# Recurrent and retention mixing block with Strassen-style FFN and embedding gate

A Trainium2 kernel in Tile, and a series of changes to it. Each change is traced through the code, then its result is given.

The kernel processes a long sequence and eight short ones in two halves, keeping activations in 68 shared SBUF rows and eight PSUM banks handed out by `new` and `ps_new`. Most weights stream through three `raw` slots and are split into `whi` and `wlo`; each product with a weight is formed by three F32R matmuls of high and low parts. Most vector, scalar and gpsimd work is written as generator jobs which `tick` advances after blocks of matmuls, and `get` or `need` drives a job to its end when its value is wanted. `late(rb)` polls the normalisation row made by `stat`, so a `get` that enters it needs `rb` to be done already. Tile adds the semaphores between accesses of the same tile in the order in which the code issues them.

## The inputs

The reference program's inputs, by name, type and shape:

~~~text
x_prompt: float32 [1, 1024, 1024]
x_sample: float32 [8, 8, 1024]
p_prompt: float32 [1, 1, 1024, 256]
p_sample: float32 [1, 8, 8, 256]
state_lru_conv: float32 [1, 8, 3, 1024]
state_lru_h: float32 [1, 8, 1024]
state_ret: float32 [1, 8, 8, 64, 128]
state_ffn_conv: float32 [1, 8, 2, 6144]
g_mix: float32 [1, 1024]
w_in: float32 [1, 1024, 7168]
w_lru_conv: float32 [1, 4, 1024]
b_lru_conv: float32 [1, 1024]
w_r: float32 [1, 16, 64, 64]
b_r: float32 [1, 1024]
w_i: float32 [1, 16, 64, 64]
b_i: float32 [1, 1024]
lru_lambda: float32 [1, 1024]
w_lru_out: float32 [1, 1024, 1024]
gn_g: float32 [1, 1024]
gn_b: float32 [1, 1024]
w_ret_out: float32 [1, 1024, 1024]
w_o: float32 [1, 1024, 1024]
g_ffn: float32 [1, 1024]
w_up: float32 [1, 1024, 6144]
w_ffn_conv: float32 [1, 3, 6144]
b_ffn_conv: float32 [1, 6144]
w_down: float32 [1, 3072, 1024]
w_ple: float32 [1, 256, 1024]
g_ple: float32 [1, 1024]
w_ple_gate: float32 [1, 1024, 1024]
g_final: float32 [1024]
~~~

## The kernel

This version passes the check below. Parts that the changes do not touch are left out, as marked.

~~~python
from collections import deque
from contextlib import ExitStack
import numpy as np
import concourse.bass as bass
import concourse.tile as tile
from concourse import mybir
F32 = mybir.dt.float32
F32R = mybir.dt.float32r
AF = mybir.ActivationFunctionType
ALU = mybir.AluOpType
EPS = 1e-6
SEQ, NSEQ, LSEQ = 1024, 8, 8
HALF = SEQ // 2
PAST = 8192
HEADS = 8
FF = 24
GRP = 4
RING = 3
RAW = 3
WIDE = 16
NROW = 68
LEAD_A, LEAD_B = 2, 4
def columns(items):
    off, where = 0, {}
    for name, n in items:
        where[name] = off
        off += n
    return where, off
VEC, NVEC = columns((
# ... lines 30 to 32 left out
CST, NCST = columns((
# ... lines 34 to 36 left out
def paired(a, b, lead):
    o = [(a, m) for m in range(lead)]
    for m in range(8):
        o.append((b, m))
        if m + lead < 8:
            o.append((a, m + lead))
    return o
PRODUCTS = {
# ... lines 45 to 47 left out
SUMS = ("s1", "s2", "s3", "s4")
CHUNK = 4
PLAIN = 4
# ... lines 51 to 65 left out
PLAN, DOWNS = ffn_plan()
# ... lines 67 to 88 left out
ORDER = slot_order(0) + slot_order(1)
NU = len(ORDER)
PACKED = [(n, i) for n, c in (("lx", 8), ("q", 4), ("k", 4), ("v", 8), ("lg", 8), ("ga", 8), ("ya", 8), ("rg", 8), ("gb", 8), ("yb", 8), ("wo", 8)) for i in range(c)]
PACKED += [("up", s * FF + f) for f in range(FF) for s in range(2)]
PACKED += [(n, i) for n, c in (("down", FF), ("ple", 2), ("gate", 8)) for i in range(c)]
WHERE = {w: i for i, w in enumerate(PACKED)}
def log_gamma():
    return np.log1p(-(2.0 ** (-5.0 - np.arange(HEADS))))
class Half:
    def __init__(self, hf):
        self.hf = hf
        self.T = HALF if hf == 0 else HALF + NSEQ * LSEQ
        self.G = 1 if hf == 0 else 2
        self.n = self.T // self.G
        self.chunks = [(c * 128, 128) for c in range(4)] + ([(512, 64)] if hf else [])
        self.groups = [slice(g * self.n, (g + 1) * self.n) for g in range(self.G)]
class Job:
    def __init__(self, owner, gen, delay, rate):
        self.owner, self.gen, self.rate, self.wait = owner, gen, rate, delay
        self.done, self.val = False, None
    def step(self):
        try:
            self.wait += next(self.gen) or 1
        except StopIteration as e:
            self.done, self.val = True, e.value
    def tick(self):
        self.wait -= self.rate
        while not self.done and self.wait <= 0:
            self.step()
    def get(self):
        while not self.done:
            self.step()
        return self.val
def value(x):
    return x.get() if isinstance(x, Job) else x
class Trunk:
    def __init__(self, ctx, tc, io):
        self.tc, self.nc, self.io = tc, tc.nc, io
        const = ctx.enter_context(tc.tile_pool(name="const", bufs=1))
        rowp = ctx.enter_context(tc.tile_pool(name="rows", bufs=1))
        psp = ctx.enter_context(tc.tile_pool(name="ps", bufs=1, space=bass.MemoryType.PSUM))
        def ct(shape, name, dt=F32):
            return const.tile(shape, dt, name=name)
        self.vec = ct([128, NVEC], "vec")
        self.cst = ct([128, NCST], "cst")
        self.ones = ct([128, 128], "ones", F32R)
        self.warm = ct([128, 128], "warm")
        self.spn = ct([128, 8], "spn")
        self.spp = ct([128, 8], "spp")
        self.stl = ct([128, 8, 27], "stl")
        self.sth = ct([128, 8, 9], "sth")
        self.stf = ct([128, 48, 18], "stf")
        self.sS = ct([128, 8, 128], "sS")
        self.small = [ct([128, 8], f"small{i}") for i in range(6)]
        self.rstd = ct([128, 2, 5], "rstd")
        self.msq = ct([128, 5], "msq")
        self.bst = ct([128, 8, 6], "bst")
        self.bag = ct([128, 8, 2], "bag")
        self.hst = ct([128, 8], "hst")
        self.hrs = ct([128, 8], "hrs")
        self.hnb = ct([128, 8], "hnb")
        self.raw = [ct([128, 8, 128], f"raw{i}") for i in range(RAW)]
        self.whi = [ct([128, 8, 128], f"whi{i}", F32R) for i in range(RING)]
        self.wlo = [ct([128, 8, 128], f"wlo{i}", F32R) for i in range(RING)]
        self.rowp = rowp
        self.banks = deque(psp.tile([128, 512], F32, name=f"bank{i}") for i in range(8))
# ... lines 155 to 160 left out
        dram = ctx.enter_context(tc.tile_pool(name="sums", bufs=1, space=bass.MemoryType.DRAM))
        self.sums = [dram.tile([128, CHUNK, len(SUMS), 512], F32, name=f"sums{i}") for i in range(FF // CHUNK)]
        self.embed = [dram.tile([128, 8, 576], F32, name=f"embed{i}") for i in range(2)]
        self.phase = ""
        self.low, self.forced = {}, {}
    def new(self, n=None, dt=F32, wide=False):
        if n is not None:
            return [self.new(dt=dt, wide=wide) for _ in range(n)]
        for _ in range(400):
            if self.wide or (self.free and not wide):
                break
            self.tick()
        i = (self.wide if wide or not self.free else self.free).popleft()
        self.low[self.phase] = min(self.low.get(self.phase, NROW), len(self.free) + len(self.wide))
        t = self.rowp.tile([128, 604 if i < WIDE else 576], dt, tag=f"row{i}", name=f"row{i}")
        self.held[id(t)] = (i, t)
        return t
    def rel(self, *rs):
        for r in rs:
            r = value(r)
            if isinstance(r, (list, tuple)):
                self.rel(*r)
            else:
                i = self.held.pop(id(r))[0]
                (self.wide if i < WIDE else self.free).append(i)
    def ps_new(self, n):
        for _ in range(400):
            if len(self.banks) >= n:
                break
            self.tick()
        return [self.banks.popleft() for _ in range(n)]
    def ps_rel(self, ps):
        self.banks.extend(ps)
    def v(self, name, m):
        c = VEC[name] + m
        return self.vec[:, c:c + 1]
    def c(self, name, w, off=0, p=128):
        c = CST[name] + off
        return self.cst[0:p, c:c + w]
    def tick(self):
        for j in list(self.jobs):
            j.tick()
        self.jobs = [j for j in self.jobs if not j.done]
    def start(self, gen, delay=0, rate=1.0):
        j = Job(self, gen, delay, rate)
        if delay <= 0:
            j.step()
        self.jobs.append(j)
        return j
    def need(self, j):
        if isinstance(j, Job) and not j.done:
            k = (self.phase, j.gen.__name__)
            self.forced[k] = self.forced.get(k, 0) + 1
        return value(j)
    def load(self, i):
        if i >= NU:
            return
        raw = self.raw[i % RAW]
        if ORDER[i][0] != "halves":
            self.nc.sync.dma_start(raw, self.io["wpk"][WHERE[ORDER[i]]])
            return
        for h, (f, p) in enumerate(ORDER[i][1:]):
            self.nc.sync.dma_start(raw[:, 4 * h:4 * h + 4].rearrange("p a b -> p (a b)"), self.half_unit(f, PRODUCTS[p][0]))
    def half_unit(self, f, name):
        if name in SUMS:
            return self.sums[f // CHUNK][:, f % CHUNK, SUMS.index(name), :]
        u, h = int(name[1]) - 1, int(name[2]) - 1
        return self.io["wpk"][WHERE[("up", u * FF + f)], :, 512 * h:512 * h + 512]
    def make_sums(self):
        nc = self.nc
        yield 30
        def src(c, name):
            u, h = int(name[1]) - 1, int(name[2]) - 1
            i = [WHERE[("up", u * FF + c * CHUNK + f)] for f in range(CHUNK)]
            st = i[1] - i[0]
            return self.io["wpk"][i[0]:i[-1] + 1:st, :, 512 * h:512 * h + 512].rearrange("f p k -> p f k")
        def dst(c, name):
            return self.sums[c][:, :, SUMS.index(name), :]
        for c in range(FF // CHUNK):
# ... lines 240 to 243 left out
            for name, more in (("s1", "a22"), ("s3", "a21"), ("s2", "s1"), ("s4", "s2")):
                nc.gpsimd.dma_start(dst(c, name), dst(c, more) if more in SUMS else src(c, more), accum_op=ALU.add)
                yield 14
    def hook(self, i, b):
        if b == 0:
            self.split_hi(i + 2)
        if b == 2:
            self.split_lo(i + 2)
        if b == 3:
            self.load(i + 5)
    def split_hi(self, i):
        if i < NU:
            self.nc.scalar.copy(self.whi[i % RING], self.raw[i % RAW])
    def split_lo(self, i):
        if i < NU:
            j = i % RING
            self.nc.vector.tensor_sub(self.wlo[j], self.raw[i % RAW], self.whi[j].bitcast(F32))
    def block(self, groups, ps, wh, wl, xp, start, stop):
        xh, xl = xp
        for w, x, s, e in ((wh, xh, start, False), (wh, xl, False, False), (wl, xh, False, stop)):
            for b, g in zip(ps, groups):
                self.nc.tensor.matmul(b[:, 0:g.stop - g.start], lhsT=w, rhs=x[:, g], start=s, stop=e)
    def begin(self, what):
        i = self.cur
        assert ORDER[i] == what, (ORDER[i], what)
        self.cur += 1
        return i
    def unit(self, H, what, specs, after=None, groups=None):
        i = self.begin(what)
        for b, (ps, xp, start, stop) in enumerate(specs):
            xp = self.need(xp)
            self.block(groups or H.groups, ps, self.whi[i % RING][:, b], self.wlo[i % RING][:, b], xp, start, stop)
            if after and b in after:
                after[b]()
            self.tick()
            self.hook(i, b)
    def first_units(self, H, xn, w):
# ... lines 281 to 296 left out
        return ps
    def gates_abreast(self, x2p, groups):
        i = [self.begin(("gate", m)) for m in range(2)]
        ps = [self.ps_new(len(groups)) for _ in range(2)]
# ... lines 301 to 310 left out
    def dense(self, H, what, xps):
        ps = self.ps_new(H.G)
        self.unit(H, what, [(ps, xps[k], k == 0, k == 7) for k in range(8)])
        return ps
    def pair(self, H, row, keep=False):
        nc = self.nc
        hi, lo = self.new(2, F32R)
        nc.scalar.copy(hi[:, 0:H.T], row[:, 0:H.T])
        yield 1
        nc.vector.tensor_sub(lo[:, 0:H.T], row[:, 0:H.T], hi[:, 0:H.T].bitcast(F32))
        if not keep:
            self.rel(row)
        return hi, lo
    def pair_scaled(self, H, row, g):
        nc = self.nc
        hi, lo = self.new(2, F32R)
        nc.scalar.activation(hi[:, 0:H.T], row[:, 0:H.T], AF.Identity, scale=g)
        yield 1
        nc.vector.scalar_tensor_tensor(
            lo[:, 0:H.T], row[:, 0:H.T], g, hi[:, 0:H.T].bitcast(F32), op0=ALU.mult, op1=ALU.subtract
        )
        return hi, lo
    def mul_ps(self, H, out, ps, row):
        for b, g in zip(ps, H.groups):
            self.nc.vector.tensor_mul(out[:, g], b[:, 0:H.n], row[:, g])
        self.ps_rel(ps)
    def add_ps(self, H, row, ps):
        for b, g in zip(ps, H.groups):
            self.nc.vector.tensor_add(row[:, g], b[:, 0:H.n], row[:, g])
        self.ps_rel(ps)
    def act_ps(self, H, out, ps, func, **kw):
        for b, g in zip(ps, H.groups):
            self.nc.scalar.activation(out[:, g], b[:, 0:H.n], func, **kw)
        self.ps_rel(ps)
    def square(self, x, ssum, m, eng=None):
        nc = self.nc
        if m == 0:
            nc.scalar.activation(ssum, x, AF.Square)
            return
        s = self.new()
        n = x.shape[1]
        nc.scalar.activation(s[:, 0:n], x, AF.Square)
        if eng and m == 7:
            return s
        yield 1
        (eng or nc.gpsimd).tensor_add(ssum, ssum, s[:, 0:n])
        self.rel(s)
    def stat(self, chunks, ssum, slot, after=None):
        nc = self.nc
        n = len(chunks)
        full = sum(nt == 128 for _, nt in chunks)
        ps = self.ps_new(1)[0]
        for c, (t0, nt) in enumerate(chunks):
            for i, x in enumerate(ssum):
                nc.tensor.matmul(
                    ps[0:nt, c:c + 1], lhsT=x[:, t0:t0 + nt], rhs=self.c("mean", 1),
                    start=i == 0, stop=i == len(ssum) - 1,
                )
        self.rel(ssum)
        nc.vector.tensor_scalar_add(self.msq[:, 0:full], ps[:, 0:full], EPS)
        if full < n:
            nc.vector.tensor_scalar_add(self.msq[0:64, full:n], ps[0:64, full:n], EPS)
        self.ps_rel([ps])
        rs = self.rstd[:, slot, 0:n]
        nc.gpsimd.tensor_tensor(rs, self.msq[:, 0:n], self.c("mhalf", 1).to_broadcast([128, n]), op=ALU.pow)
        if after:
            after()
        yield 3
        hi, lo = self.new(2, F32R)
        nc.vector.tensor_mul(
            hi[:, 0:128 * full].rearrange("p (c t) -> p c t", c=full),
            self.c("ident", 128).unsqueeze(1).to_broadcast([128, full, 128]),
            rs[:, 0:full].unsqueeze(2).to_broadcast([128, full, 128]),
        )
        if full < n:
            nc.vector.tensor_mul(
                hi[0:64, 128 * full:128 * full + 64], self.c("ident", 64, p=64), rs[0:64, full:n].to_broadcast([64, 64])
            )
        for c, (t0, nt) in enumerate(chunks):
            nc.vector.scalar_tensor_tensor(
                lo[0:nt, t0:t0 + nt], self.c("ident", nt, p=nt), rs[0:nt, c:c + 1], hi[0:nt, t0:t0 + nt].bitcast(F32),
                op0=ALU.mult, op1=ALU.subtract,
            )
        yield 4
        rb = self.new()
        for t0, nt, k in ((0, 128 * full, 128), (128 * full, 64, 64))[:1 + (full < n)]:
            ps = self.ps_new(1)[0]
            for i, d in enumerate((hi, lo)):
                nc.tensor.matmul(ps[:, 0:nt], lhsT=self.ones[0:k, :], rhs=d[0:k, t0:t0 + nt], start=i == 0, stop=i == 1)
            nc.scalar.copy(rb[:, t0:t0 + nt], ps[:, 0:nt])
            self.ps_rel([ps])
        self.rel(hi, lo)
        return rb
    def bt(self, ap):
        return ap.rearrange("p (b t) -> p b t", b=NSEQ)
    def seqs(self, xf, w):
        return self.bt(xf[:, 512 + w:512 + w + NSEQ * (8 + w)])
    def evac_flat(self, H, ps, xf, rb, w):
        nc = self.nc
        if not H.hf:
            nc.vector.tensor_mul(xf[:, w:w + 512], ps[0][:, 0:512], rb[:, 0:512])
        else:
            nc.vector.tensor_mul(xf[:, w:w + 288], ps[0][:, 0:288], rb[:, 0:288])
            nc.vector.tensor_mul(xf[:, w + 288:w + 512], ps[1][:, 0:224], rb[:, 288:512])
            nc.vector.tensor_mul(
                self.seqs(xf, w)[:, :, w:w + 8], self.bt(ps[1][:, 224:288]), self.bt(rb[:, 512:576])
            )
        self.ps_rel(ps)
    def prefix(self, H, xf, st, w):
        nc = self.nc
        nc.gpsimd.tensor_copy(xf[:, 0:w], st[:, 0:w])
        if H.hf:
            nc.gpsimd.tensor_copy(self.seqs(xf, w)[:, :, 0:w], self.bt(st[:, w:9 * w]))
    def suffix(self, H, xf, st, w):
        nc = self.nc
        nc.gpsimd.tensor_copy(st[:, 0:w], xf[:, 512:512 + w])
        if H.hf:
            nc.gpsimd.tensor_copy(self.bt(st[:, w:9 * w]), self.seqs(xf, w)[:, :, 8:8 + w])
    def conv(self, H, xf, w, wcol, bcol, out=None):
        nc = self.nc
        n = 512 + (NSEQ * (8 + w) if H.hf else 0)
        t = self.new(wide=True)
        nc.scalar.activation(t[:, 0:n], xf[:, 0:n], AF.Identity, bias=bcol, scale=wcol(0))
        yield 2
        for j in range(1, w + 1):
# ... lines 436 to 444 left out
    def compact(self, H, row):
        return [row[:, 0:512]] + ([self.bt(row[:, 512:576])] if H.hf else [])
    def split_flat(self, H, t, w, j):
        return [t[:, j:j + 512]] + ([self.seqs(t, w)[:, :, j:j + 8]] if H.hf else [])
    def softplus(self):
# ... lines 450 to 452 left out
        G = nc.gpsimd
# ... lines 454 to 471 left out
    def x_in(self, H):
        return self.io["xA"] if H.hf == 0 else self.io["xB"]
    def p0_stat(self, H):
        nc = self.nc
        T = H.T
        ssum = self.new()
        xs = []
        def fetch():
            xs.append(self.new())
            nc.sync.dma_start(xs[-1][:, 0:T], self.x_in(H)[:, len(xs) - 1, :])
        for _ in range(3):
            fetch()
            yield 5
        yield 6
        for k in range(8):
            yield from self.square(xs[k][:, 0:T], ssum[:, 0:T], k)
            self.rel(xs[k])
            if k < 5:
                fetch()
            yield 7
        yield 4
        return (yield from self.stat(H.chunks, [ssum], H.hf))
    def p0(self, H, xn):
        nc = self.nc
        T = H.T
        xs = []
        def fetch():
            xs.append(self.new())
            nc.sync.dma_start(xs[-1][:, 0:T], self.x_in(H)[:, len(xs) - 1, :])
        fetch()
        fetch()
        yield 6
        for k in range(8):
            if k < 6:
                fetch()
            xn.append((yield from self.pair_scaled(H, xs[k], self.v("g_mix", k))))
            self.rel(xs[k])
            yield 4
    def gate_weights(self, wait):
        nc = self.nc
        w, his, los = self.new(4), [], []
        for j in range(2):
            for s in range(2):
                nc.sync.dma_start(w[2 * j + s][:, 0:512], self.io["wri"][j, :, s * 512:(s + 1) * 512])
        yield wait
        for x in w:
            hi, lo = self.new(2, F32R)
            nc.scalar.copy(hi[:, 0:512], x[:, 0:512])
            yield 1
            nc.vector.tensor_sub(lo[:, 0:512], x[:, 0:512], hi[:, 0:512].bitcast(F32))
            self.rel(x)
            his.append(hi)
            los.append(lo)
            yield 1
        return his, los
    def j_lx(self, H, m, ps, xf, rb, wri, rs, gis):
        nc = self.nc
        T = H.T
        self.evac_flat(H, ps, xf, self.need(rb), 3)
        yield 1
        self.suffix(H, xf, self.stl[:, m], 3)
        xc = self.new()
        yield from self.conv(H, xf, 3, lambda j: self.v("cw", 8 * j + m), self.v("cb", m), out=xc)
        yield 3
        xp = yield from self.pair(H, xc, keep=True)
        yield 4 if H.hf else 9
        his, los = self.need(wri)
        c0 = (m % 4) * 128
        pg = [self.ps_new(H.G) for _ in range(2)]
        for j in range(2):
            s = 2 * j + m // 4
            self.block(H.groups, pg[j], his[s][:, c0:c0 + 128], los[s][:, c0:c0 + 128], xp, True, True)
        self.rel(xp)
        yield 1
        r, gi = self.new(2)
        self.act_ps(H, r, pg[0], AF.Sigmoid, bias=self.v("b_r", m))
        self.act_ps(H, gi, pg[1], AF.Sigmoid, bias=self.v("b_i", m))
        yield 2
        nc.gpsimd.tensor_mul(gi[:, 0:T], gi[:, 0:T], xc[:, 0:T])
        self.rel(xc)
        rs[m], gis[m] = r, gi
    def lru(self, H, rs, gis, hs, wri, lx):
        nc = self.nc
        T = H.T
        for j in lx:
            self.need(j)
        self.rel(wri)
        a = [None] * 8
        def square(m):
            t = self.new()
            nc.scalar.activation(t[:, 0:T], a[m][:, 0:T], AF.Square)
            return t
        def rest(m, t):
            nc.vector.scalar_tensor_tensor(rs[m][:, 0:T], t[:, 0:T], 1.0, rs[m][:, 0:T], op0=ALU.add, op1=ALU.mult)
            self.rel(t)
        t = None
        for m in range(8):
            a[m] = self.new()
            nc.scalar.activation(a[m][:, 0:T], rs[m][:, 0:T], AF.Exp, scale=self.spn[:, m:m + 1])
            yield 1
            if t is not None:
                rest(m - 1, t)
            nc.scalar.activation(rs[m][:, 0:T], rs[m][:, 0:T], AF.Tanh, scale=self.spp[:, m:m + 1])
# ... lines 575 to 617 left out
    def rotary(self, H, ps, tab, dst):
        nc = self.nc
        T = H.T
# ... lines 621 to 683 left out
    def masked_q(self, q, ch, n):
        w = 2 * n
        per = 512 // w
        qm = self.new(4 // per)
        for p in range(4):
            self.nc.gpsimd.tensor_mul(
                qm[p // per][:, (p % per) * w:(p % per + 1) * w].rearrange("p (h i) -> p h i", h=2),
                q[p][:, ch].unsqueeze(1).to_broadcast([128, 2, n]),
                self.c("hmask", 2).unsqueeze(2).to_broadcast([128, 2, n]),
            )
        return qm
    def retention(self, H, q, k, vt, ogn):
# ... lines 696 to 701 left out
        for c in range(4):
# ... lines 703 to 751 left out
            for s in range(2):
# ... lines 753 to 756 left out
                S = self.sS[:, 4 * s:4 * s + 4].rearrange("p h e -> p (h e)")
# ... lines 758 to 777 left out
    def sample_prepare(self, q, k, vt):
        s0 = self.new(8)
        for h in range(8):
            self.nc.sync.dma_start(s0[h][:, 0:512], self.io["s0"][:, h])
        qm = self.masked_q(q, slice(512, 576), 64)[0]
        yield
        yield s0, qm
# ... lines 785 to 825 left out
        def masked(h):
            kx = self.new()
            kin = ktm[0:64, (h // 2) * 128:(h // 2) * 128 + 128].rearrange("p (d h x) -> p d h x", d=2, h=2)[:, :, h % 2, :]
            nc.gpsimd.tensor_mul(
                kx[0:64, 0:512].rearrange("p (b d x) -> p b d x", b=8, d=2),
                kin.unsqueeze(1).to_broadcast([64, 8, 2, 32]),
                self.c("kmask", 8, off=h * 8, p=64).unsqueeze(2).unsqueeze(3).to_broadcast([64, 8, 2, 32]),
            )
            return kx
# ... lines 835 to 875 left out
    def j_gate(self, H, ps, rb):
        t = self.new()
        self.mul_ps(H, t, ps, rb)
        yield 1
        self.nc.scalar.activation(t[:, 0:H.T], t[:, 0:H.T], AF.Sigmoid)
        return t
    def j_proj(self, H, ps, t, m1):
        t = self.need(t)
        self.mul_ps(H, t, ps, t)
        if m1 is None:
            return t
        yield 1
        self.nc.vector.tensor_add(t[:, 0:H.T], t[:, 0:H.T], m1[:, 0:H.T])
        self.rel(m1)
        yield 1
        return (yield from self.pair(H, t))
    def branch(self, H, xn, rb, ga, ya, src, lead, m1=None, hook=None):
        sg, out = {}, []
        def gate(m):
            sg[m] = self.start(self.j_gate(H, self.dense(H, (ga, m), xn), rb))
        for m in range(lead):
# ... lines 897 to 905 left out
    def j_lg(self, H, ps, rb, h):
        nc = self.nc
        T = H.T
# ... lines 909 to 917 left out
    def j_silu(self, H, ps, rb):
        nc = self.nc
        T = H.T
# ... lines 921 to 928 left out
    def j_gated(self, H, ogn, srg, h):
        s = self.need(srg)
        eng = self.nc.gpsimd if h % 2 else self.nc.vector
        eng.tensor_mul(ogn[:, 0:H.T], ogn[:, 0:H.T], s[:, 0:H.T])
        self.rel(s)
        yield 1 + h % 2
        return (yield from self.pair(H, ogn))
    def j_wo(self, H, ps, x, m, sq):
        self.add_ps(H, x, ps)
        yield 1
# ... lines 939 to 946 left out
    def operands(self, H, x1, x1p, X, held):
        nc = self.nc
        V = nc.vector
        T, n = H.T, H.T // 2
        h1, h2 = slice(0, n), slice(n, T)
        def split(row, names):
            hi, lo = self.new(2, F32R)
            held.extend((hi, lo))
            nc.scalar.copy(hi[:, 0:T], row[:, 0:T])
            yield 1
            V.tensor_sub(lo[:, 0:T], row[:, 0:T], hi[:, 0:T].bitcast(F32))
            for name, h in zip(names, (h1, h2)):
                X[name].append((hi[:, h], lo[:, h]))
# ... lines 960 to 982 left out
    def second(self, H, xf, w):
        n = H.T // 2
        o = [(xf[:, w + n:w + 512], lambda b: b[:, 0:512 - n])]
        if H.hf:
            o.append((self.seqs(xf, w)[:, :, w:w + 8], lambda b: self.bt(b[:, 512 - n:n])))
        return o
    def step(self, H, X, prep, rb, P, f, p):
# ... lines 990 to 1009 left out
        for kk in range(4):
# ... lines 1011 to 1013 left out
            xh, xl = xs[kk]
            wh, wl = self.whi[i % RING][:, b], self.wlo[i % RING][:, b]
            mm = nc.tensor.matmul
            mm(out, lhsT=wh, rhs=xh, start=first and kk == 0, stop=False, skip_group_check=True)
            mm(out, lhsT=wh, rhs=xl, start=False, stop=False, skip_group_check=True)
            mm(out, lhsT=wl, rhs=xh, start=False, stop=kk == 3, skip_group_check=True)
            if kk % 2:
                self.tick()
            self.hook(i, b)
        V = nc.vector
        if p == 1:
# ... lines 1025 to 1029 left out
        if p == 2:
            s["xg"] = self.new(wide=True)
            self.prefix(H, s["xg"], self.stf[:, f], 2)
            s["c11"] = self.start(self.j_first(H, rb, s["xg"], s.pop("a")))
        elif p == 6:
            V.tensor_add(r2, out, r1)
            self.ps_rel([s.pop(6)])
        elif p == 7:
            V.tensor_add(r1, out, r2)
            self.ps_rel([s.pop(7)])
        elif p == 5:
            s["v"] = self.new()
            V.scalar_tensor_tensor(s["v"][:, n:2 * n], out, -1.0, r1, op0=ALU.mult, op1=ALU.subtract)
        elif p == 4:
            V.tensor_sub(s["v"][:, 0:n], out, r1)
            self.ps_rel([s.pop(4)])
            xv = self.new(wide=True)
            self.prefix(H, xv, self.stf[:, FF + f], 2)
            s["val"] = self.start(self.j_value(H, rb, s["v"], xv, FF + f))
        else:
            V.tensor_add(r2, out, r2)
            self.ps_rel([s.pop("c")])
            gate = self.start(self.j_gelu(H, rb, row, s["c11"], s["xg"], f))
            s["hp"] = self.start(self.j_val(H, s["val"], gate), delay=6)
    def up(self, H, u, x1p, rb, P):
        f, s = u % FF, u // FF
        xf = self.new(wide=True)
        self.prefix(H, xf, self.stf[:, u], 2)
        j = self.j_up(H, u, self.dense(H, ("up", u), x1p), xf, rb)
        if s == 0:
            P.setdefault(f, {})["gate"] = self.start(self.j_act(j))
        else:
            P[f]["hp"] = self.start(self.j_val(H, self.start(j), P[f]["gate"]), delay=6)
    def j_up(self, H, u, ps, xf, rb):
        r = yield from self.late(rb)
        self.evac_flat(H, ps, xf, r, 2)
        yield 1
        return (yield from self.j_conv(H, u, xf))
    def j_act(self, up):
        t, n = yield from up
        yield 2
        self.nc.scalar.activation(t[:, 0:n], t[:, 0:n], AF.Gelu_apprx_tanh)
        return t
    def late(self, rb):
        while not rb.done:
            yield 0.5
        return rb.val
    def j_first(self, H, rb, xg, bank):
        n = H.T // 2
        r = yield from self.late(rb)
        self.nc.vector.tensor_mul(xg[:, 2:2 + n], bank[:, 0:n], r[:, 0:n])
        self.ps_rel([bank])
    def j_value(self, H, rb, v, xv, u):
        r = yield from self.late(rb)
        for o, a, b in zip(self.split_flat(H, xv, 2, 2), self.compact(H, v), self.compact(H, r)):
            self.nc.gpsimd.tensor_mul(o, a, b)
        self.rel(v)
        yield 2
        return (yield from self.j_conv(H, u, xv))
    def j_conv(self, H, u, xf):
        self.suffix(H, xf, self.stf[:, u], 2)
        return (yield from self.conv(H, xf, 2, lambda j: self.v("fw", 48 * j + u), self.v("fb", u)))
    def j_gelu(self, H, rb, row, c11, xg, f):
        n = H.T // 2
        r = yield from self.late(rb)
        for o, of in self.second(H, xg, 2):
            self.nc.gpsimd.tensor_mul(o, of(row[:, n:2 * n]), of(r[:, n:2 * n]))
        self.rel(row)
        yield 1
        self.need(c11)
        return (yield from self.j_act(self.j_conv(H, f, xg)))
    def j_val(self, H, val, gate):
        t, n = self.need(val)
        g = self.need(gate)
        h = self.new()
        for o, a, b in zip(self.compact(H, h), self.split_flat(H, g, 2, 0), self.split_flat(H, t, 2, 0)):
            self.nc.vector.tensor_mul(o, a, b)
        self.rel(g, t)
        yield 2
        return (yield from self.pair(H, h))
    def j_down(self, H, ps, x, last):
        self.add_ps(H, x, ps)
        if not last:
            return None
        yield 1
        return (yield from self.pair(H, x, keep=True))
    def down(self, H, d, P, x1):
        g, j = divmod(d, GRP)
        i = self.begin(("down", d))
        last = g == FF // GRP - 1
        out = []
        for mi in range(2):
            ps = self.ps_new(H.G)
            for kk in range(GRP):
                b = GRP * mi + kk
                self.block(
                    H.groups, ps, self.whi[i % RING][:, b], self.wlo[i % RING][:, b], self.need(P[GRP * g + kk]["hp"]), kk == 0, kk == GRP - 1
                )
                self.tick()
                self.hook(i, b)
            out.append(self.start(self.j_down(H, ps, x1[2 * j + mi], last)))
        if j == GRP - 1:
            for kk in range(GRP):
                self.rel(P.pop(GRP * g + kk)["hp"])
        return out if last else []
    def ple(self, H, j, pp, esum):
        i = self.begin(("ple", j))
        for mi in range(4):
            ps = self.ps_new(H.G)
            for kk in range(2):
                b = 2 * mi + kk
                self.block(H.groups, ps, self.whi[i % RING][:, b], self.wlo[i % RING][:, b], self.need(pp[kk]), kk == 0, kk == 1)
                self.tick()
                self.hook(i, b)
            self.start(self.j_ple(H, ps, 4 * j + mi, esum))
        if j:
            self.rel(pp)
    def j_ple(self, H, ps, m, esum):
        e = self.new()
        self.act_ps(H, e, ps, AF.Copy)
        self.nc.scalar.dma_start(self.embed[H.hf][:, m, 0:H.T], e[:, 0:H.T])
        yield 1
        yield from self.square(e[:, 0:H.T], esum[:, 0:H.T], m)
        self.rel(e)
    def stat_later(self, H, esum):
        yield 1
        return (yield from self.stat(H.chunks, [esum], H.hf))
    def j_embed(self, H, pe, rb):
        r = self.need(rb)
        for m in range(8):
            self.nc.vector.scalar_tensor_tensor(
                pe[m][:, 0:H.T], pe[m][:, 0:H.T], self.v("g_ple", m), r[:, 0:H.T], op0=ALU.mult, op1=ALU.mult
            )
            yield 3
        self.rel(rb)
    def j_out(self, ps, g, x, pe, ssum, m, eng):
        nc = self.nc
        n = g.stop - g.start
        s = self.new()
        for b, o in zip(ps, range(0, n, 288)):
            w = min(288, n - o) if len(ps) > 1 else n
            nc.scalar.activation(s[:, o:o + w], b[:, 0:w], AF.Sigmoid)
        self.ps_rel(ps)
        yield 1
        nc.vector.tensor_mul(s[:, 0:n], s[:, 0:n], pe[:, g])
        nc.vector.tensor_add(x[:, g], x[:, g], s[:, 0:n])
        self.rel(s)
        yield 1
        return (yield from self.square(x[:, g], ssum[:, 0:n], m, eng))
    def j_final(self, H, g, x3, outs, ssum, slot, last):
        nc = self.nc
        n = g.stop - g.start
        def after():
            for m in range(8):
                nc.scalar.activation(x3[m][:, g], x3[m][:, g], AF.Identity, scale=self.v("g_final", m))
        yield 2
        sums = [ssum] + [s for s in [self.need(j) for j in outs] if s is not None]
        if not last:
            yield 14 if H.hf else 5
        chunks = [(t, min(128, n - t)) for t in range(0, n, 128)]
        rb = yield from self.stat(chunks, sums, slot, after if last else None)
        if not last:
            yield 2
        dst = self.io["yA"] if H.hf == 0 else self.io["yB"]
        for m in range(8):
            x = x3[m][:, g]
# ... lines 1196 to 1204 left out
    def run(self, H, res, nxt):
        nc = self.nc
        T = H.T
# ... lines 1208 to 1284 left out
        og = []
        def hook(m):
            if m == LEAD_B - 3:
                self.need(rt)
                self.rel(q, k)
                for h in range(8):
                    og.append(self.start(self.j_gated(H, ogn[h], srg[h], h), delay=2 * h))
        self.phase = f"{H.hf} yb"
        mg = self.branch(H, xn, rb, "gb", "yb", og, LEAD_B, m1, hook)
        self.rel(og, xn, rb)
        self.phase = f"{H.hf} wo"
        xr = {}
        def xload(m):
            xr[m] = self.new()
            nc.sync.dma_start(xr[m][:, 0:T], self.x_in(H)[:, m, :])
        for m in range(3):
            xload(m)
        srcp = self.io["pA"] if H.hf == 0 else self.io["pB"]
        def j_p(kk):
            p = self.new()
            nc.sync.dma_start(p[:, 0:T], srcp[:, kk, :])
            yield 10
            return (yield from self.pair(H, p))
        pp = [self.start(j_p(kk), delay=8 + kk) for kk in range(2)]
        sq = [self.new()]
        x1p = []
        for m in range(8):
            if m + 3 < 8:
                xload(m + 3)
            ps = self.dense(H, ("wo", m), mg)
            x1p.append(self.start(self.j_wo(H, ps, xr[m], m, sq)))
        x1 = [xr[m] for m in range(8)]
        self.rel(mg)
        def stat2():
            yield 8
            for j in x1p:
                self.need(j)
            return (yield from self.stat(H.chunks, sq, H.hf))
        rb = self.start(stat2())
        self.phase = f"{H.hf} ffn"
        n = T // 2
        X = {x: [] for _, x in PRODUCTS.values()}
        held = []
        prep = self.start(self.operands(H, x1, x1p, X, held), delay=10)
        P = {}
        esum = self.new()
        emb = None
        for what, *x in PLAN:
            if what == "step":
                if x == [PLAIN, 1]:
                    prep.get()
                    self.rel(x1p[:4])
                    for r in x1p[4:]:
                        for name, h in (("b21", slice(0, n)), ("b22", slice(n, T))):
                            X[name].append(tuple(y[:, h] for y in r.get()))
                self.step(H, X, prep, rb, P, *x)
            elif what == "up":
                self.up(H, *x, x1p, rb, P)
            elif what == "ple":
                self.ple(H, *x, pp, esum)
                if x == [1]:
                    emb = self.start(self.stat_later(H, esum), delay=10)
            else:
                self.down(H, *x, P, x1)
        self.rel(held, x1p[4:])
        pe = []
        for m in range(8):
            pe.append(self.new())
            nc.sync.dma_start(pe[m][:, 0:T], self.embed[H.hf][:, m, 0:T])
        emb = self.start(self.j_embed(H, pe, emb), delay=10)
        self.phase = f"{H.hf} down"
        x2p = []
        nres = {}
        for d in range(DOWNS, FF):
            if nxt is not None and d == FF - 2:
                nres["xn"] = []
                nres["rb"] = rbn
# ... lines 1362 to 1387 left out
        def end():
            for j in fin:
                self.need(j)
            self.rel(x1, pe)
            yield 1
# ... lines 1393 to 1396 left out
    def main(self):
        nc = self.nc
        io = self.io
        A, B = Half(0), Half(1)
        with self.tc.manual_schedule():
# ... lines 1402 to 1409 left out
            T = A.T
            xs = []
            def x_load():
                x = self.new()
                nc.sync.dma_start(x[:, 0:T], self.x_in(A)[:, len(xs), :])
                xs.append(x)
            ws, whs, wls = {}, {}, {}
            res = {"xn": [], "w": (whs, wls)}
            def w_load(i, h):
                ws[i, h] = self.new()
                nc.sync.dma_start(ws[i, h][:, 0:512], io["wpk"][i, :, 512 * h:512 * h + 512])
            def w_hi(i, h):
                whs[i, h] = self.new(dt=F32R)
                nc.scalar.copy(whs[i, h][:, 0:512], ws[i, h][:, 0:512])
            def w_lo(eng, i, h):
                wls[i, h] = self.new(dt=F32R)
                eng.tensor_sub(wls[i, h][:, 0:512], ws[i, h][:, 0:512], whs[i, h][:, 0:512].bitcast(F32))
                self.rel(ws[i, h])
            def x_split():
                k = len(res["xn"])
                g = self.pair_scaled(A, xs[k], self.v("g_mix", k))
                try:
                    while True:
                        next(g)
                except StopIteration as e:
                    res["xn"].append(e.value)
# ... lines 1436 to 1445 left out
            self.load(3)
            nc.sync.dma_start(self.cst, io["cst"])
            nc.scalar.dma_start(self.vec[:, 8:NVEC], io["vec"][:, 8:NVEC])
            nc.sync.dma_start(self.stl, io["stl"])
            self.load(4)
            w_hi(0, 0)
            w_lo(nc.vector, 0, 0)
            x_split()
            w_hi(1, 0)
            w_lo(nc.gpsimd, 1, 0)
            x_split()
            x_split()
            w_hi(0, 1)
            w_lo(nc.vector, 0, 1)
            w_hi(1, 1)
            w_lo(nc.gpsimd, 1, 1)
            for _ in range(5):
                x_split()
            nc.sync.dma_start(self.sth, io["sth"])
            res["wri"] = self.start(self.gate_weights(14))
            def rstd():
                acc = []
                for k in range(8):
                    sq = self.new()
                    if k < 5:
                        nc.scalar.activation(sq[:, 0:T], xs[k][:, 0:T], AF.Square)
                    else:
                        nc.vector.tensor_mul(sq[:, 0:T], xs[k][:, 0:T], xs[k][:, 0:T])
                    self.rel(xs[k])
                    yield 0.5
                    if k in (0, 4):
                        acc.append(sq)
                        continue
                    eng = nc.gpsimd if k < 4 else nc.vector
                    eng.tensor_add(acc[-1][:, 0:T], acc[-1][:, 0:T], sq[:, 0:T])
                    self.rel(sq)
                nc.vector.tensor_add(acc[0][:, 0:T], acc[0][:, 0:T], acc[1][:, 0:T])
                self.rel(acc[1])
                yield 17
                return (yield from self.stat(A.chunks, [acc[0]], 0))
            res["rb"] = self.start(rstd(), delay=6)
            def softplus():
                yield 30
                self.softplus()
                nc.sync.dma_start(self.stf, io["stf"])
            self.start(softplus())
            self.start(self.make_sums())
            nres = self.run(A, res, B)
            self.run(B, nres, None)
            for j in self.jobs:
                j.get()
            assert self.cur == NU and len(self.free) + len(self.wide) == NROW and len(self.banks) == 8
OUTS = {
    "yA": (128, 8, 512), "yB": (128, 8, 576), "oS": (128, 1024), "os0": (128, 8, 512),
    "ostl": (128, 8, 27), "osth": (128, 8, 9), "ostf": (128, 48, 18),
}
def units(w):
    K, M = w.shape
    return w.reshape(K // 128, 128, M // 128, 128).transpose(2, 1, 0, 3).reshape(M // 128, 128, K)
# ... lines 1505 to 1519 left out
def chan(x):
    n = x.shape[-1] // 128
    return x.reshape(-1, n, 128).transpose(2, 0, 1).reshape(128, -1)
def constants():
    f = np.zeros((128, NCST), np.float32)
    def put(name, x, off=0):
        x = np.asarray(x)
        c = CST[name] + off
        f[:x.shape[0], c:c + x.shape[1]] = x
# ... lines 1529 to 1553 left out
def rotary_tables():
# ... lines 1555 to 1558 left out
    for hf in range(2):
        pos = np.arange(HALF) + HALF * hf
        e = np.arange(HALF) + 1.0
        if hf:
            pos = np.concatenate([pos, np.tile(PAST + np.arange(LSEQ), NSEQ)])
            e = np.concatenate([e, np.tile(np.arange(LSEQ) + 1.0, NSEQ)])
# ... lines 1565 to 1599 left out
    def state(s, zeros):
        b, w, n = s.shape
        y = s.reshape(b, w, n // 128, 128).transpose(3, 2, 0, 1).reshape(128, n // 128, b * w)
        return np.concatenate([np.zeros((128, n // 128, w), np.float32), y], 2)
# ... lines 1604 to 1609 left out
def unpack(r):
    y = np.concatenate([r["yA"], r["yB"]], 2).transpose(1, 0, 2).reshape(1024, 1088).T
    yp, ys = y[:SEQ][None], y[SEQ:].reshape(NSEQ, LSEQ, 1024)
    def state(s, w):
        n = s.shape[1]
        s = s.reshape(128, n, 9, w).transpose(2, 3, 1, 0).reshape(9, w, n * 128)
        return s[None, :1], s[None, 1:]
# ... lines 1617 to 1619 left out
    S = r["oS"].reshape(2, 2, 32, 4, 2, 128)
# ... lines 1621 to 1623 left out
    return tuple(np.ascontiguousarray(o) for o in outs)
def body(tc, io):
    with ExitStack() as ctx:
        Trunk(ctx, tc, io).main()
def kernel(**inputs):
# ... lines 1629 to 1632 left out
    io = {n: nc.dram_tensor(n, x.shape, F32, kind="ExternalInput").ap() for n, x in arrays.items()}
    for n, s in OUTS.items():
        io[n] = nc.dram_tensor(n, s, F32, kind="ExternalOutput").ap()
# ... lines 1636 to 1640 left out
~~~

## The check

Each version is built for the chip and then run in the instruction-level simulator with its race detector on. The run must end, and the outputs must be finite and agree with the reference within bounds. A version can fail by a data race (a PSUM bank conflict among them), a semaphore race, a deadlock, NaN or inf, wrong values, a read of memory that it has not written, or a refusal by the build. The simulator fills memory that was never written with NaN and refuses most reads of bytes that still belong to an earlier tile. Tile gives a tile its slot at its first write; tiles of one tag take their slots in the order in which the code first writes them, while other ready work may be reordered; a deadlock over slots is found when the kernel is built.

## Change 1, to the kernel above

This one passes the check and is taken as given; some later changes start from it.

~~~diff
--- before.py
+++ after.py
@@ -133,6 +133,7 @@
         self.cst = ct([128, NCST], "cst")
         self.ones = ct([128, 128], "ones", F32R)
         self.warm = ct([128, 128], "warm")
+        self.b_sw = ct([128, 8], "b_sw")
         self.spn = ct([128, 8], "spn")
         self.spp = ct([128, 8], "spp")
         self.stl = ct([128, 8, 27], "stl")
@@ -355,7 +356,7 @@
         yield 1
         (eng or nc.gpsimd).tensor_add(ssum, ssum, s[:, 0:n])
         self.rel(s)
-    def stat(self, chunks, ssum, slot, after=None):
+    def stat(self, chunks, ssum, slot, after=None, slack=(3, 4)):
         nc = self.nc
         n = len(chunks)
         full = sum(nt == 128 for _, nt in chunks)
@@ -391,7 +392,7 @@
                 lo[0:nt, t0:t0 + nt], self.c("ident", nt, p=nt), rs[0:nt, c:c + 1], hi[0:nt, t0:t0 + nt].bitcast(F32),
                 op0=ALU.mult, op1=ALU.subtract,
             )
-        yield 4
+        yield slack[1]
         rb = self.new()
         for t0, nt, k in ((0, 128 * full, 128), (128 * full, 64, 64))[:1 + (full < n)]:
             ps = self.ps_new(1)[0]
@@ -509,10 +510,14 @@
             yield 4
     def gate_weights(self, wait):
         nc = self.nc
-        w, his, los = self.new(4), [], []
-        for j in range(2):
-            for s in range(2):
-                nc.sync.dma_start(w[2 * j + s][:, 0:512], self.io["wri"][j, :, s * 512:(s + 1) * 512])
+        w, his, los = self.new(2), [], []
+        for s in range(2):
+            for b in range(2):
+                for g in range(2):
+                    nc.sync.dma_start(
+                        w[s][64 * b:64 * b + 64, 0:512].rearrange("p (m x) -> p m x", m=4)[:, :, 64 * (g ^ b):64 * (g ^ b) + 64],
+                        self.io["wri"][g, 64 * b:64 * b + 64, 512 * s:512 * s + 512].rearrange("p (m x) -> p m x", m=4)[:, :, 64 * b:64 * b + 64],
+                    )
         yield wait
         for x in w:
             hi, lo = self.new(2, F32R)
@@ -536,16 +541,25 @@
         xp = yield from self.pair(H, xc, keep=True)
         yield 4 if H.hf else 9
         his, los = self.need(wri)
-        c0 = (m % 4) * 128
+        cols = slice((m % 4) * 128, (m % 4) * 128 + 128)
+        wh, wl = his[m // 4], los[m // 4]
         pg = [self.ps_new(H.G) for _ in range(2)]
+        xh, xl = xp
+        for w, x, start, stop in ((wh, xh, True, False), (wh, xl, False, False), (wl, xh, False, True)):
+            for b, g in enumerate(H.groups):
+                for j in range(2):
+                    rows = slice(64 * j, 64 * j + 64)
+                    nc.tensor.matmul(pg[j][b][:, 0:H.n], lhsT=w[rows, cols], rhs=x[rows, g], start=start, stop=stop)
+        self.rel(xp)
+        yield 1
+        r, gi = self.new(2)
         for j in range(2):
-            s = 2 * j + m // 4
-            self.block(H.groups, pg[j], his[s][:, c0:c0 + 128], los[s][:, c0:c0 + 128], xp, True, True)
-        self.rel(xp)
-        yield 1
-        r, gi = self.new(2)
-        self.act_ps(H, r, pg[0], AF.Sigmoid, bias=self.v("b_r", m))
-        self.act_ps(H, gi, pg[1], AF.Sigmoid, bias=self.v("b_i", m))
+            rows = slice(64 * j, 64 * j + 64)
+            for b, g in zip(pg[j], H.groups):
+                own, other = rows, slice(64 - 64 * j, 128 - 64 * j)
+                nc.scalar.activation(r[rows, g], b[own, 0:H.n], AF.Sigmoid, bias=self.v("b_r", m)[own])
+                nc.scalar.activation(gi[rows, g], b[other, 0:H.n], AF.Sigmoid, bias=self.b_sw[other, m:m + 1])
+            self.ps_rel(pg[j])
         yield 2
         nc.gpsimd.tensor_mul(gi[:, 0:T], gi[:, 0:T], xc[:, 0:T])
         self.rel(xc)
@@ -1153,7 +1167,7 @@
         self.rel(e)
     def stat_later(self, H, esum):
         yield 1
-        return (yield from self.stat(H.chunks, [esum], H.hf))
+        return (yield from self.stat(H.chunks, [esum], H.hf, slack=(6, 7)))
     def j_embed(self, H, pe, rb):
         r = self.need(rb)
         for m in range(8):
@@ -1319,7 +1333,7 @@
             yield 8
             for j in x1p:
                 self.need(j)
-            return (yield from self.stat(H.chunks, sq, H.hf))
+            return (yield from self.stat(H.chunks, sq, H.hf, slack=(6, 7)))
         rb = self.start(stat2())
         self.phase = f"{H.hf} ffn"
         n = T // 2
@@ -1462,6 +1476,9 @@
             for _ in range(5):
                 x_split()
             nc.sync.dma_start(self.sth, io["sth"])
+            c = VEC["b_i"]
+            for j in range(2):
+                nc.sync.dma_start(self.b_sw[64 - 64 * j:128 - 64 * j, :], io["vec"][64 * j:64 * j + 64, c:c + 8])
             res["wri"] = self.start(self.gate_weights(14))
             def rstd():
                 acc = []
~~~

## Change 2, to the kernel above

This one passes the check and is taken as given; a later change starts from it.

~~~diff
--- before.py
+++ after.py
@@ -355,7 +355,7 @@
         yield 1
         (eng or nc.gpsimd).tensor_add(ssum, ssum, s[:, 0:n])
         self.rel(s)
-    def stat(self, chunks, ssum, slot, after=None):
+    def stat(self, chunks, ssum, slot, after=None, slack=(3, 4)):
         nc = self.nc
         n = len(chunks)
         full = sum(nt == 128 for _, nt in chunks)
@@ -375,7 +375,7 @@
         nc.gpsimd.tensor_tensor(rs, self.msq[:, 0:n], self.c("mhalf", 1).to_broadcast([128, n]), op=ALU.pow)
         if after:
             after()
-        yield 3
+        yield slack[0]
         hi, lo = self.new(2, F32R)
         nc.vector.tensor_mul(
             hi[:, 0:128 * full].rearrange("p (c t) -> p c t", c=full),
@@ -391,7 +391,7 @@
                 lo[0:nt, t0:t0 + nt], self.c("ident", nt, p=nt), rs[0:nt, c:c + 1], hi[0:nt, t0:t0 + nt].bitcast(F32),
                 op0=ALU.mult, op1=ALU.subtract,
             )
-        yield 4
+        yield slack[1]
         rb = self.new()
         for t0, nt, k in ((0, 128 * full, 128), (128 * full, 64, 64))[:1 + (full < n)]:
             ps = self.ps_new(1)[0]
@@ -1084,7 +1084,7 @@
         for o, a, b in zip(self.split_flat(H, xv, 2, 2), self.compact(H, v), self.compact(H, r)):
             self.nc.gpsimd.tensor_mul(o, a, b)
         self.rel(v)
-        yield 2
+        yield 2 if u % FF == FF - 1 else 4
         return (yield from self.j_conv(H, u, xv))
     def j_conv(self, H, u, xf):
         self.suffix(H, xf, self.stf[:, u], 2)
@@ -1095,7 +1095,7 @@
         for o, of in self.second(H, xg, 2):
             self.nc.gpsimd.tensor_mul(o, of(row[:, n:2 * n]), of(r[:, n:2 * n]))
         self.rel(row)
-        yield 1
+        yield 1 if f == FF - 1 else 3
         self.need(c11)
         return (yield from self.j_act(self.j_conv(H, f, xg)))
     def j_val(self, H, val, gate):
@@ -1118,16 +1118,21 @@
         i = self.begin(("down", d))
         last = g == FF // GRP - 1
         out = []
-        for mi in range(2):
-            ps = self.ps_new(H.G)
-            for kk in range(GRP):
-                b = GRP * mi + kk
-                self.block(
-                    H.groups, ps, self.whi[i % RING][:, b], self.wlo[i % RING][:, b], self.need(P[GRP * g + kk]["hp"]), kk == 0, kk == GRP - 1
-                )
-                self.tick()
-                self.hook(i, b)
-            out.append(self.start(self.j_down(H, ps, x1[2 * j + mi], last)))
+        order = [(mi, kk) for mi in range(2) for kk in range(GRP)]
+        if last and j == 0:
+            order.sort(key=lambda x: x[1] == GRP - 1)
+        ps = {}
+        for s, (mi, kk) in enumerate(order):
+            if mi not in ps:
+                ps[mi] = self.ps_new(H.G)
+            b = GRP * mi + kk
+            self.block(
+                H.groups, ps[mi], self.whi[i % RING][:, b], self.wlo[i % RING][:, b], self.need(P[GRP * g + kk]["hp"]), kk == 0, kk == GRP - 1
+            )
+            self.tick()
+            self.hook(i, s)
+            if kk == GRP - 1:
+                out.append(self.start(self.j_down(H, ps[mi], x1[2 * j + mi], last)))
         if j == GRP - 1:
             for kk in range(GRP):
                 self.rel(P.pop(GRP * g + kk)["hp"])
@@ -1153,7 +1158,7 @@
         self.rel(e)
     def stat_later(self, H, esum):
         yield 1
-        return (yield from self.stat(H.chunks, [esum], H.hf))
+        return (yield from self.stat(H.chunks, [esum], H.hf, slack=(6, 7)))
     def j_embed(self, H, pe, rb):
         r = self.need(rb)
         for m in range(8):
@@ -1319,7 +1324,7 @@
             yield 8
             for j in x1p:
                 self.need(j)
-            return (yield from self.stat(H.chunks, sq, H.hf))
+            return (yield from self.stat(H.chunks, sq, H.hf, slack=(6, 7)))
         rb = self.start(stat2())
         self.phase = f"{H.hf} ffn"
         n = T // 2
~~~

## Change 3, to the kernel above

~~~diff
--- before.py
+++ after.py
@@ -355,7 +355,7 @@
         yield 1
         (eng or nc.gpsimd).tensor_add(ssum, ssum, s[:, 0:n])
         self.rel(s)
-    def stat(self, chunks, ssum, slot, after=None):
+    def stat(self, chunks, ssum, slot, after=None, slack=(3, 4)):
         nc = self.nc
         n = len(chunks)
         full = sum(nt == 128 for _, nt in chunks)
@@ -375,7 +375,7 @@
         nc.gpsimd.tensor_tensor(rs, self.msq[:, 0:n], self.c("mhalf", 1).to_broadcast([128, n]), op=ALU.pow)
         if after:
             after()
-        yield 3
+        yield slack[0]
         hi, lo = self.new(2, F32R)
         nc.vector.tensor_mul(
             hi[:, 0:128 * full].rearrange("p (c t) -> p c t", c=full),
@@ -391,7 +391,7 @@
                 lo[0:nt, t0:t0 + nt], self.c("ident", nt, p=nt), rs[0:nt, c:c + 1], hi[0:nt, t0:t0 + nt].bitcast(F32),
                 op0=ALU.mult, op1=ALU.subtract,
             )
-        yield 4
+        yield slack[1]
         rb = self.new()
         for t0, nt, k in ((0, 128 * full, 128), (128 * full, 64, 64))[:1 + (full < n)]:
             ps = self.ps_new(1)[0]
@@ -1153,7 +1153,7 @@
         self.rel(e)
     def stat_later(self, H, esum):
         yield 1
-        return (yield from self.stat(H.chunks, [esum], H.hf))
+        return (yield from self.stat(H.chunks, [esum], H.hf, slack=(6, 7)))
     def j_embed(self, H, pe, rb):
         r = self.need(rb)
         for m in range(8):
@@ -1319,7 +1319,7 @@
             yield 8
             for j in x1p:
                 self.need(j)
-            return (yield from self.stat(H.chunks, sq, H.hf))
+            return (yield from self.stat(H.chunks, sq, H.hf, slack=(6, 7)))
         rb = self.start(stat2())
         self.phase = f"{H.hf} ffn"
         n = T // 2
~~~

The change gives `stat` a `slack` parameter for its two waits and passes `(6, 7)` from `stat_later` and `stat2`. Two things are to be checked: whether `rb` is done before `j_val` or `down` calls `get()` on a job still in `late(rb)`, and whether no other `stat` writes the same `rstd` slot during the longer first wait.

`stat2` first steps when it is started and yields 8; `stat` then yields 6 and 7, so `rb` is done on the 21st tick. Every `up` ticks 8 times in `unit`, and `P[f]["hp"]` needs two `up` calls plus `delay=6`, so the first `j_val` steps on tick 22 or later. `step` needs `X["b21"]` and `X["b22"]`, filled at `[PLAIN, 1]`; the `x1p` pairs released there are read by `up`, so the `up` units come first. `down` reads four `hp` entries, which take more units still. Every `get()` that enters `late(rb)` finds `rb.done` true.

`stat2` writes its `rstd` slot at tick 8 and reads it for `hi` and `lo` at tick 14. `stat_later` uses the same slot `H.hf`, but follows the 8 ticks of `ple` 1, a delay of 10 and a yield of 1: tick 19 or later. Its own six-tick window is closed by `need(rb)` in `j_embed`, 10 ticks after the plan, before the `down` units that follow the plan, which include 22 and 23 and so give at least 16 ticks, are over. `j_final` sums `j_out` results, made after those units. `p0_stat` for half 1 writes slot 1 while half 0 uses slot 0.

Verdict: it passes the check.

Result: the version passed the check.

## Change 4, to the kernel above

~~~diff
--- before.py
+++ after.py
@@ -355,7 +355,7 @@
         yield 1
         (eng or nc.gpsimd).tensor_add(ssum, ssum, s[:, 0:n])
         self.rel(s)
-    def stat(self, chunks, ssum, slot, after=None):
+    def stat(self, chunks, ssum, slot, after=None, slack=(3, 4)):
         nc = self.nc
         n = len(chunks)
         full = sum(nt == 128 for _, nt in chunks)
@@ -375,7 +375,7 @@
         nc.gpsimd.tensor_tensor(rs, self.msq[:, 0:n], self.c("mhalf", 1).to_broadcast([128, n]), op=ALU.pow)
         if after:
             after()
-        yield 3
+        yield slack[0]
         hi, lo = self.new(2, F32R)
         nc.vector.tensor_mul(
             hi[:, 0:128 * full].rearrange("p (c t) -> p c t", c=full),
@@ -536,11 +536,15 @@
         xp = yield from self.pair(H, xc, keep=True)
         yield 4 if H.hf else 9
         his, los = self.need(wri)
-        c0 = (m % 4) * 128
+        cols = slice((m % 4) * 128, (m % 4) * 128 + 128)
+        wh, wl = his[m // 4], los[m // 4]
         pg = [self.ps_new(H.G) for _ in range(2)]
-        for j in range(2):
-            s = 2 * j + m // 4
-            self.block(H.groups, pg[j], his[s][:, c0:c0 + 128], los[s][:, c0:c0 + 128], xp, True, True)
+        xh, xl = xp
+        for w, x, start, stop in ((wh, xh, True, False), (wh, xl, False, False), (wl, xh, False, True)):
+            for b, g in enumerate(H.groups):
+                for j in range(2):
+                    rows = slice(64 * j, 64 * j + 64)
+                    nc.tensor.matmul(pg[j][b][:, 0:H.n], lhsT=w[rows, cols], rhs=x[rows, g], start=start, stop=stop)
         self.rel(xp)
         yield 1
         r, gi = self.new(2)
~~~

The change adds a `slack` parameter to `stat` that no caller sets, and replaces the two `block` calls in `j_lx` with matmuls over 64-row halves of `his[m // 4]` and `los[m // 4]`. Two things are to be checked: whether those tiles, as `gate_weights` fills them, hold both gates' weights, and whether each `pg[j]` carries on all partitions what `act_ps` takes for `r` or `gi`.

`gate_weights` loads `self.io["wri"][j, :, s * 512:(s + 1) * 512]` into `w[2 * j + s]` and appends in that order. So `his[0]` and `his[1]` are the two column halves of gate 0, while `his[2]` and `his[3]` are gate 1. In `j_lx`, `m` runs from 0 to 7, so `m // 4` is 0 or 1. `wh` and `wl` are always gate 0's tiles, and no matmul in `j_lx` reads gate 1's tiles any more.

In the new loop `j` no longer selects a gate; it selects `rows`, 0 to 63 or 64 to 127. `pg[0]` accumulates gate 0's columns over channels 0 to 63 only, and `pg[1]` the same columns over channels 64 to 127. They are separate banks and are never added.

`act_ps` then takes all 128 partitions of `pg[0]` as `r`, with half of the contraction missing, and all of `pg[1]` as `gi`, with the wrong gate's weights under `b_i`. The truncated `r` is formed first, the foreign `gi` second; both go to `lru` through `rs[m]` and `gis[m]`, so the recurrent states and everything computed from them are wrong.

Verdict: it gives wrong values.

Result: the version gave wrong values.

~~~text
output 0 (1, 1024, 1024): relative error 7.686e-02 (under 2e-2 is asked for); farthest at (0, 432, 704): -2.6634387969970703 for -3.2452430725097656
output 1 (8, 8, 1024): relative error 2.050e-02 (under 2e-2 is asked for); farthest at (4, 7, 122): 0.8532616496086121 for 0.9840869903564453
output 2 (1, 1, 3, 1024): relative error 5.932e-07 (under 2e-2 is asked for); farthest at (0, 0, 2, 982): -3.11330246925354 for -3.113298177719116
output 3 (1, 1, 1024): relative error 6.409e-01 (under 2e-2 is asked for); farthest at (0, 0, 769): 0.16219666600227356 for 3.450871467590332
output 4 (1, 1, 8, 64, 128): relative error 7.809e-07 (under 2e-2 is asked for); farthest at (0, 0, 6, 17, 91): -1.238236904144287 for -1.2382252216339111
[cut]
~~~

## Change 5, on top of change 2

~~~diff
--- before.py
+++ after.py
@@ -355,7 +355,7 @@
         yield 1
         (eng or nc.gpsimd).tensor_add(ssum, ssum, s[:, 0:n])
         self.rel(s)
-    def stat(self, chunks, ssum, slot, after=None, slack=(3, 4)):
+    def stat(self, chunks, ssum, slot, after=None):
         nc = self.nc
         n = len(chunks)
         full = sum(nt == 128 for _, nt in chunks)
@@ -375,7 +375,7 @@
         nc.gpsimd.tensor_tensor(rs, self.msq[:, 0:n], self.c("mhalf", 1).to_broadcast([128, n]), op=ALU.pow)
         if after:
             after()
-        yield slack[0]
+        yield 3
         hi, lo = self.new(2, F32R)
         nc.vector.tensor_mul(
             hi[:, 0:128 * full].rearrange("p (c t) -> p c t", c=full),
@@ -391,7 +391,7 @@
                 lo[0:nt, t0:t0 + nt], self.c("ident", nt, p=nt), rs[0:nt, c:c + 1], hi[0:nt, t0:t0 + nt].bitcast(F32),
                 op0=ALU.mult, op1=ALU.subtract,
             )
-        yield slack[1]
+        yield 4
         rb = self.new()
         for t0, nt, k in ((0, 128 * full, 128), (128 * full, 64, 64))[:1 + (full < n)]:
             ps = self.ps_new(1)[0]
@@ -1084,7 +1084,7 @@
         for o, a, b in zip(self.split_flat(H, xv, 2, 2), self.compact(H, v), self.compact(H, r)):
             self.nc.gpsimd.tensor_mul(o, a, b)
         self.rel(v)
-        yield 2 if u % FF == FF - 1 else 4
+        yield 2
         return (yield from self.j_conv(H, u, xv))
     def j_conv(self, H, u, xf):
         self.suffix(H, xf, self.stf[:, u], 2)
@@ -1095,7 +1095,7 @@
         for o, of in self.second(H, xg, 2):
             self.nc.gpsimd.tensor_mul(o, of(row[:, n:2 * n]), of(r[:, n:2 * n]))
         self.rel(row)
-        yield 1 if f == FF - 1 else 3
+        yield 1
         self.need(c11)
         return (yield from self.j_act(self.j_conv(H, f, xg)))
     def j_val(self, H, val, gate):
@@ -1158,7 +1158,7 @@
         self.rel(e)
     def stat_later(self, H, esum):
         yield 1
-        return (yield from self.stat(H.chunks, [esum], H.hf, slack=(6, 7)))
+        return (yield from self.stat(H.chunks, [esum], H.hf))
     def j_embed(self, H, pe, rb):
         r = self.need(rb)
         for m in range(8):
@@ -1324,7 +1324,7 @@
             yield 8
             for j in x1p:
                 self.need(j)
-            return (yield from self.stat(H.chunks, sq, H.hf, slack=(6, 7)))
+            return (yield from self.stat(H.chunks, sq, H.hf))
         rb = self.start(stat2())
         self.phase = f"{H.hf} ffn"
         n = T // 2
~~~

The change restores the original waits in `stat`, `j_value` and `j_gelu`, and keeps the reordered blocks of the last group's first `down` unit. Two things are to be checked: whether enough `banks` are free for both entries of `ps` to stay open together, and whether `hook(i, s)` leaves the `whi` and `wlo` slots of unit `i` intact until the deferred blocks have read them.

`self.banks` holds eight banks, and `H.G` is 1 or 2, so the two entries of `ps` take at most four. The unit with `last and j == 0` needs `P[23]["hp"]`, which is set by the `step` branch that has just returned `s.pop("c")`; banks 4, 6 and 7 of that chain go back in its earlier branches, and `j_first` returns the other. `j_down` runs `add_ps`, which ends in `ps_rel`, on its first step inside `start`. A `stat` job holds one bank and returns it before it yields, making five of eight. Each `mi` has its own banks, and the Trainium skill's PSUM page states that a first matmul clears bits only in its own bank, so interleaving leaves both sums whole.

The order is blocks 0, 1, 2, 4, 5, 6, 3, 7, with `s` from 0 to 7. `hook(i, s)` calls `split_hi(i + 2)`, `split_lo(i + 2)` and `load(i + 5)` at `s` 0, 2 and 3, all on index `(i + 2) % 3`. The deferred blocks read `i % 3`, which is next written by `split_hi(i + 3)` from unit `i + 1`, issued after block 7.

Verdict: it passes the check.

Result: the version passed the check.

## Change 6, on top of change 1

~~~diff
--- before.py
+++ after.py
@@ -376,7 +376,7 @@
         nc.gpsimd.tensor_tensor(rs, self.msq[:, 0:n], self.c("mhalf", 1).to_broadcast([128, n]), op=ALU.pow)
         if after:
             after()
-        yield 3
+        yield slack[0]
         hi, lo = self.new(2, F32R)
         nc.vector.tensor_mul(
             hi[:, 0:128 * full].rearrange("p (c t) -> p c t", c=full),
@@ -1167,7 +1167,7 @@
         self.rel(e)
     def stat_later(self, H, esum):
         yield 1
-        return (yield from self.stat(H.chunks, [esum], H.hf, slack=(6, 7)))
+        return (yield from self.stat(H.chunks, [esum], H.hf))
     def j_embed(self, H, pe, rb):
         r = self.need(rb)
         for m in range(8):
~~~

The change makes the first wait in `stat` follow `slack[0]` and returns `stat_later` to the default waits, so only `stat2` uses `(6, 7)`. Two things are to be checked: whether `rb` from `stat2` is done before any `get()` reaches a job waiting in `late(rb)`, and whether no other `stat` rewrites the same `rstd` slot before `hi` and `lo` are formed from it.

`stat2` is started without delay and yields 8 at once. With `slack=(6, 7)` obeyed in full it steps at ticks 8 and 14 and returns at tick 21. A `j_val` from `up` is started after two `dense` calls of 8 ticks each, with `delay=6`: it calls `need(val)` on tick 22 or later. A `j_val` from `step` also needs the `b21` and `b22` operands supplied at `[PLAIN, 1]`, and the `up` units stand ahead of that point because they read the `x1p[:4]` released there. `down` needs four `hp` entries. No `get()` meets `late(rb)` with `rb` unfinished.

The power result is put in `self.rstd[:, slot, 0:n]` at tick 8, and both `hi` and `lo` are formed in the step at tick 14. `stat_later` shares slot `H.hf`, but needs the 8 ticks of `ple` 1, its delay of 10 and its own `yield 1`, so it writes no sooner than tick 19. `p0_stat` for half 1 uses slot 1 while half 0 uses slot 0, and `j_final` sums `j_out` results that come after the `down` units. The slot is still `stat2`'s own when it is read.

Verdict: it passes the check.

Result: the version passed the check.

## Change 7, on top of change 1

~~~diff
--- before.py
+++ after.py
@@ -376,7 +376,7 @@
         nc.gpsimd.tensor_tensor(rs, self.msq[:, 0:n], self.c("mhalf", 1).to_broadcast([128, n]), op=ALU.pow)
         if after:
             after()
-        yield 3
+        yield slack[0]
         hi, lo = self.new(2, F32R)
         nc.vector.tensor_mul(
             hi[:, 0:128 * full].rearrange("p (c t) -> p c t", c=full),
@@ -510,14 +510,10 @@
             yield 4
     def gate_weights(self, wait):
         nc = self.nc
-        w, his, los = self.new(2), [], []
-        for s in range(2):
-            for b in range(2):
-                for g in range(2):
-                    nc.sync.dma_start(
-                        w[s][64 * b:64 * b + 64, 0:512].rearrange("p (m x) -> p m x", m=4)[:, :, 64 * (g ^ b):64 * (g ^ b) + 64],
-                        self.io["wri"][g, 64 * b:64 * b + 64, 512 * s:512 * s + 512].rearrange("p (m x) -> p m x", m=4)[:, :, 64 * b:64 * b + 64],
-                    )
+        w, his, los = self.new(4), [], []
+        for j in range(2):
+            for s in range(2):
+                nc.sync.dma_start(w[2 * j + s][:, 0:512], self.io["wri"][j, :, s * 512:(s + 1) * 512])
         yield wait
         for x in w:
             hi, lo = self.new(2, F32R)
~~~

The change makes the first wait in `stat` follow `slack[0]` and returns `gate_weights` to loading four full tiles, leaving the 64-row matmuls in `j_lx`. Two things are to be checked: whether `rb` is done before any `get()` enters `late(rb)`, and whether `his[m // 4]` and `los[m // 4]` hold both gates' columns in the layout that the `own` and `other` slices assume.

`stat2` yields 8, and `stat` now yields 6 and 7 for it, so `rb` is done at tick 21. The first `j_val` follows two `up` units of 8 ticks and a delay of 6, at tick 22 or later, so its `get()` finds `rb` finished. The waits hold.

`gate_weights` now loads `self.io["wri"][j, :, s * 512:(s + 1) * 512]` into `w[2 * j + s]`. `his` has four entries: 0 and 1 are gate 0, 2 and 3 are gate 1. `j_lx` still takes `his[m // 4]` and `los[m // 4]`, with `m // 4` equal to 0 or 1, so it reads gate 0's tiles alone.

`pg[j]` holds gate 0's 128 columns contracted over `rows`. The `own` half becomes `r`. The `other` half, which should be gate 1's columns for those rows, is gate 0's block between channel half `j` and the opposite output half. `gi` is the sigmoid of that value plus `b_sw`, and `wri[1]` contributes nothing to it. `gi` multiplies `xc` and enters `lru`, so the recurrent state and all that depends on it are wrong.

Verdict: it gives wrong values.

Result: the version gave wrong values.

~~~text
output 0 (1, 1024, 1024): relative error 7.204e-02 (under 2e-2 is asked for); farthest at (0, 682, 2): -1.3007309436798096 for -1.8561729192733765
output 1 (8, 8, 1024): relative error 1.912e-02 (under 2e-2 is asked for); farthest at (4, 6, 523): 2.707814931869507 for 2.587522029876709
output 2 (1, 1, 3, 1024): relative error 5.932e-07 (under 2e-2 is asked for); farthest at (0, 0, 2, 982): -3.11330246925354 for -3.113298177719116
output 3 (1, 1, 1024): relative error 6.000e-01 (under 2e-2 is asked for); farthest at (0, 0, 769): 0.16219666600227356 for 3.450871467590332
output 4 (1, 1, 8, 64, 128): relative error 7.809e-07 (under 2e-2 is asked for); farthest at (0, 0, 6, 17, 91): -1.238236904144287 for -1.2382252216339111
[cut]
~~~
